# A change to a kernel

A Trainium2 kernel in Tile for eight cores. Each change is traced through the code before it is run; then its result is given, and at the end why.

## The inputs

From the reference program:

~~~python
D_MODEL = 2048
BATCH = 1
SEQ = 512
DEPTH = 1
HEAD_DIM = 128
ROPE_THETA = 10000.0
BLOCK = 128
A_PATTERNS = ((128, 1), (512, 4), (2048, 16))
A_HEADS_PER_GROUP = 4
A_GROUPS = len(A_PATTERNS)
A_HEADS = A_HEADS_PER_GROUP * A_GROUPS
A_QKV = A_HEADS * HEAD_DIM
A_OUT = A_HEADS_PER_GROUP * HEAD_DIM
B_Q_HEADS = 8
B_KV_HEADS = 2
B_GROUP = B_Q_HEADS // B_KV_HEADS
B_WINDOW = 128
B_Q = B_Q_HEADS * HEAD_DIM
B_KV = B_KV_HEADS * HEAD_DIM
IN_COLS = 3 * A_QKV + B_Q + 2 * B_KV + 2 * D_MODEL
PEER_HEADS = 8
PEER_QDIM = 256
PEER_HALF = PEER_QDIM // 2
N_KEYS = 128
N_EXPERTS = N_KEYS * N_KEYS
PEER_TOPK = 16
PEER_CHUNK = 128
PLE_DIM = 256
LN_EPS = 1e-5
DN_ALPHA = (2 * DEPTH) ** 0.25
DN_BETA = (8 * DEPTH) ** -0.25
kernel_name = "hybrid_dilated_swa_peer_deepnorm"
_drawn_inputs = setup_float32
def setup_float32(seed: int = 0) -> dict:
    key = jax.random.key(0)
    ks = jax.random.split(key, 18)
    f = jnp.float32
    def nrm(k, shape, scale):
        return jax.random.normal(k, shape, f) * scale
    return {
        "x": nrm(ks[0], (BATCH, SEQ, D_MODEL), 1.0),
        "p": nrm(ks[1], (DEPTH, BATCH, SEQ, PLE_DIM), 1.0),
        "w_in": nrm(ks[2], (DEPTH, D_MODEL, IN_COLS), D_MODEL ** -0.5),
        "sinks": nrm(ks[3], (DEPTH, B_Q_HEADS), 0.5),
        "w_branch_a": nrm(ks[4], (DEPTH, A_OUT, D_MODEL), A_OUT ** -0.5),
        "w_branch_b": nrm(ks[5], (DEPTH, B_Q, D_MODEL), B_Q ** -0.5),
        "w_out": nrm(ks[6], (DEPTH, D_MODEL, D_MODEL), DN_BETA * D_MODEL ** -0.5),
        "ln1_g": 1.0 + nrm(ks[7], (DEPTH, D_MODEL), 0.02),
        "ln1_b": nrm(ks[8], (DEPTH, D_MODEL), 0.02),
        "peer_wq": nrm(ks[9], (DEPTH, D_MODEL, PEER_HEADS * PEER_QDIM), D_MODEL ** -0.5),
        "peer_subkeys": nrm(ks[10], (DEPTH, PEER_HEADS, 2, N_KEYS, PEER_HALF), PEER_HALF ** -0.5),
        "peer_u": nrm(ks[11], (DEPTH, N_EXPERTS, D_MODEL), D_MODEL ** -0.5),
        "peer_v": nrm(ks[12], (DEPTH, N_EXPERTS, D_MODEL), DN_BETA * PEER_HEADS ** -0.5),
        "ple_gate": nrm(ks[13], (DEPTH, D_MODEL, D_MODEL), D_MODEL ** -0.5),
        "ple_proj": nrm(ks[14], (DEPTH, PLE_DIM, D_MODEL), DN_BETA * PLE_DIM ** -0.5),
        "ln2_g": 1.0 + nrm(ks[15], (DEPTH, D_MODEL), 0.02),
        "ln2_b": nrm(ks[16], (DEPTH, D_MODEL), 0.02),
    }
def setup_float32(seed=0):
    import zlib
    import numpy as np
    out = dict(_drawn_inputs(seed))
    spreads = {}
    factors = {'sinks': 8.0, 'ln2_g': 2.748, 'ln2_b': 2.901}
    for name, (base, spread) in spreads.items():
        noise = np.random.default_rng([zlib.crc32(name.encode()), seed]).standard_normal(out[name].shape)
        drawn = base * np.exp(spread * noise) if base else spread * noise
        out[name] = __import__('jax').numpy.asarray(drawn.astype(out[name].dtype))
    for name, factor in factors.items():
        out[name] = (out[name] * factor).astype(out[name].dtype)
    return out
def setup_inputs():
    return {k: jnp.asarray(v).astype(jnp.bfloat16) for k, v in setup_float32(0).items()}
~~~

## The kernel

This version passes the check below. Parts that the changes do not touch are left out, as marked.

~~~python
import numpy as np
import concourse.bass as bass
import concourse.tile as tile
from concourse import mybir
from concourse.kernels.custom_comms import mesh
BF = mybir.dt.bfloat16
F32 = mybir.dt.float32
U32 = mybir.dt.uint32
ALU = mybir.AluOpType
ACTF = mybir.ActivationFunctionType
AX = mybir.AxisListType
RG = [list(range(8))]
# ... lines 13 to 29 left out
def _tables():
    inv = 1.0 / (10000.0 ** (np.arange(0, 128, 2, dtype=np.float32) / np.float32(128)))
    tau = np.arange(512)
    nat = 2 * (tau % 256) + tau // 256
    ang = nat.astype(np.float32)[None, :] * inv.astype(np.float32)[:, None]
    c, s = np.cos(ang), np.sin(ang)
    rope = np.stack([np.concatenate([c, c], 0), np.concatenate([s, -s], 0)]).astype(np.float32)
    i = np.arange(128)
    blk = np.arange(128)
    off = 2 * (blk % 64) + blk // 64
# ... lines 40 to 46 stand in the diff
        g1o, g2o = dd % 2 == 0, dd % 8 == 0
        ok = [g0(0), g0(1), g1d, g2d, g0(-1), g0(0), g0(1), g1o, g1d, g2o, g2d]
        ma[p] = np.where(np.concatenate(ok, 1), 0.0, NEG)
    dq = off[:, None] - off[None, :]
    mb = np.where(np.concatenate([(dq + 128 >= 0) & (dq + 128 <= 127), (dq >= 0)], 1), 0.0, NEG)
# ... lines 52 to 58 stand in the diff
    import ml_dtypes
# ... lines 60 to 66 stand in the diff
    pid = nc.partition_id()
    par = pid % 2
    slot = pid // 2
    kvh = pid // 4
    x_d = ins["x"][0]
# ... lines 72 to 85 stand in the diff
                    nc.scalar.mul(out, in_, scale)
            else:
                if scale is None:
                    nc.vector.tensor_copy(out, in_)
# ... lines 90 to 96 stand in the diff
            return ps.tile([128, 8, 128], BF, name="auxt", tag="aux", bufs=2)
        def utr():
            return ps.tile([128, 8, 128], BF, name="utr", tag="utr", bufs=2)
        def b4(shape, dt, name):
            return blk.tile(shape, dt, name=name, tag="blk")
        def t8(shape, dt, name):
            return b8.tile(shape, dt, name=name, tag="b8")
        def sm2(shape, dt, name):
            return wk.tile(shape, dt, name=name, tag="t2", bufs=5)
        def a2a(out, in_):
            mesh.tile_mesh_alltoall_device(tc, out, in_, replica_groups=RG)
        def ag(out, in_):
            mesh.tile_mesh_allgather_device(tc, out, in_, "R p f -> S p R f", replica_groups=RG)
        with tc.manual_schedule(engines={mybir.EngineType.PE}):
            clock = [0.0]
            later = []
            def after(delay, cost, fn):
                later.append((clock[0] + delay, len(later), cost, fn))
            def due(limit):
                while True:
# ... lines 117 to 123 left out
            def pe(cost, fn, arrive=0.0):
                due(max(clock[0], arrive))
                clock[0] = max(clock[0], arrive)
                fn()
                clock[0] += cost
            fillers = []
            def fill():
                while any(e is not None for e in later):
                    nxt = min(e[0] for e in later if e is not None)
                    if nxt <= clock[0] or not fillers:
                        due(max(nxt, clock[0]))
                    else:
# ... lines 136 to 154 stand in the diff
                for h in range(2):
                    t = b4([128, 8, 256], BF, "wpair")
# ... lines 157 to 165 stand in the diff
            nc.scalar.dma_start(out=snk_b[:], in_=ins["sinks"][0:1, :].to_broadcast([128, 1]))
            ma = b4([128, 1408], BF, "ma")
            nc.scalar.dma_start(out=ma[:], in_=ma_d[bass.ds(par, 1), :, :].rearrange("a p t -> p (a t)"))
# ... lines 169 to 183 stand in the diff
                nc.sync.dma_start(out=lnr[n * 16:(n + 1) * 16, :], in_=ins[nm][0].rearrange("(c p) -> c p", p=128))
            wba = wk.tile([128, 4, 256], BF, name="wba", tag="ra")
            nc.sync.dma_start(out=wba[:], in_=ins["w_branch_a"][0].rearrange("(k p) c -> p k c", p=128))
            wbb = b4([128, 8, 256], BF, "wbb")
            nc.sync.dma_start(out=wbb[:], in_=ins["w_branch_b"][0].rearrange("(k p) c -> p k c", p=128))
            wo = []
            for k in range(2):
                t = b4([128, 2048], BF, "wo")
                nc.sync.dma_start(out=t[:], in_=ins["w_out"][0][k * 128:(k + 1) * 128, :])
                wo.append(t)
            xT = [t8([128, 8, 512], BF, "xT") for _ in range(2)]
            def x_block(tb):
                for h in range(2):
                    t = utr()
                    for k in range(8):
                        nc.tensor.transpose(t[:, k, :], xr[tb][:, (h * 8 + k) * 128:(h * 8 + k + 1) * 128], ident)
                    ov = xT[h][:].rearrange("p k (a m) -> p k a m", a=2)[:, :, :, tb * 64:(tb + 1) * 64]
                    evac(ov, t[:].rearrange("p k (m a) -> p k a m", a=2))
# ... lines 202 to 277 stand in the diff
                if kind == "b":
                    nc.scalar.activation(mx[:, 3:4], snk[:, 1:2], ACTF.Exp, bias=mx[:, 1:2])
                    nc.vector.tensor_tensor(mx[:, 2:3], mx[:, 2:3], mx[:, 3:4], ALU.add)
                nc.vector.reciprocal(mx[:, 2:3], mx[:, 2:3])
                def second():
                    t = auxt()
                    for m in range(n):
                        nc.tensor.transpose(t[:, m, :], pb[:, m * 128:(m + 1) * 128], ident)
                    pt = sm2([128, 7, 128], BF, "pt")
                    evac(pt[:, 0:n, :], t[:, 0:n, :])
                    def third():
                        o = aux()
                        for m in range(n):
                            nc.tensor.matmul(o[:, 0:128], pt[:, m, :], pieces[m][2], start=m == 0, stop=m == n - 1)
                        ob = wk.tile([128, 128], BF, name="ob", tag="ob")
                        nc.vector.tensor_scalar(ob[:], o[:, 0:128], mx[:, 2:3], None, ALU.mult)
                        def fourth():
                            t2 = auxt()
                            nc.tensor.transpose(t2[:, 0, :], ob[:], ident)
                            nc.scalar.copy(dst, t2[:, 0, :] if kind == "a" else t2[:, 0, :].rearrange("p (a m) -> p a m", a=2))
                            if done is not None:
                                done()
                        after(0.6 + n * 0.07, 0.07, fourth)
                    after(0.6 + n * 0.18, n * 0.07, third)
                after(1.2 + n * 0.35, n * 0.07, second)
            osA = cst.tile([128, 256], BF, name="osA")
            osB = cst.tile([128, 512], BF, name="osB")
            orA = b4([128, 8, 256], BF, "orA")
            orB = t8([128, 8, 512], BF, "orB")
            ob_v = osB[:].rearrange("p (a m) -> p a m", a=2)
# ... lines 308 to 336 stand in the diff
                st = [0]
                def part():
                    for k in range(st[0], st[0] + 4):
                        nc.tensor.matmul(q[:], gw[n](k, c), xall(k), start=k == 0, stop=k == 15)
                    st[0] += 4
                    if st[0] == 16:
                        nc.scalar.activation(sg[:, n * 2 + c, :], q[:], ACTF.Tanh, scale=0.5)
# ... lines 344 to 357 left out
            def tables():
# ... lines 359 to 362 left out
                for c in range(2):
                    nc.tensor.transpose(t[:, c, :], sk[:, c, :], ident)
                nc.scalar.copy(skT[:], t[:, 0:2, :])
            def p_table():
                t = utr()
                for tb in range(4):
                    for h in range(2):
                        nc.tensor.transpose(t[:, h * 4 + tb, :], pr[:, tb, h * 128:(h + 1) * 128], ident)
                for c in range(2):
# ... lines 372 to 396 stand in the diff
                    for c in range(16):
                        nc.tensor.matmul(st[:, 0:2 * n], ones, cat[:, c, :, :], start=c == 0, stop=c == 15)
                    mv = wk.tile([128, 3, n], F32, name="mv", tag="mv")
                    nc.vector.tensor_copy(mv[:, 0:2, :], st[:, 0:2 * n].rearrange("p (a t) -> p a t", a=2))
                    nc.vector.tensor_tensor(mv[:, 2, :], mv[:, 0, :], mv[:, 0, :], ALU.mult)
                    nc.vector.scalar_tensor_tensor(mv[:, 1, :], mv[:, 1, :], 1e-5, mv[:, 2, :], ALU.add, ALU.subtract)
                    nc.scalar.activation(mv[:, 1, :], mv[:, 1, :], ACTF.Sqrt)
                    nc.vector.reciprocal(mv[:, 1, :], mv[:, 1, :])
                    shp = [128, 16, n]
                    nc.vector.tensor_tensor(y, y, mv[:, 0:1, :].to_broadcast(shp), ALU.subtract)
                    nc.vector.tensor_tensor(y, y, mv[:, 1:2, :].to_broadcast(shp), ALU.mult)
# ... lines 408 to 414 stand in the diff
            sgv = sg[:].rearrange("p n (r t) -> p n r t", r=8)
            def branch(h, c, mg):
                hs = slice(h * 32, (h + 1) * 32)
                y = mm()
                for i in range(8):
                    nc.tensor.matmul(y[:, 256:512], wbb[:, i, c * 128:(c + 1) * 128],
                                     orB[:, i, :].rearrange("p (r t) -> p r t", r=8)[:, :, hs], start=i == 0, stop=i == 7)
                for j in range(4):
                    nc.tensor.matmul(y[:, 0:256], wba[:, j, c * 128:(c + 1) * 128], oA[:, j, :, hs], start=j == 0, stop=j == 3)
                m1 = wk.tile([128, 2, 256], BF, name="m1", tag="m1")
# ... lines 425 to 435 left out
            def mixed(h, mr):
                hs = slice(h * 32, (h + 1) * 32)
                q = aux()
                for r in range(8):
                    nc.tensor.matmul(q[:], ident, mr[:, r, :], start=r == 0, stop=r == 7)
                y = h1f[:, :, hs]
                nc.vector.scalar_tensor_tensor(y, xm[:, :, hs], ALPHA, q[:].rearrange("p (c t) -> p c t", c=16), ALU.mult, ALU.add)
                h1s = wk.tile([128, 16, 32], BF, name="h1s", tag="h1s", bufs=1)
                def cont():
# ... lines 445 to 451 stand in the diff
            tv = cst.tile([128, 4, 2, 16], F32, name="tv")
            ti = cst.tile([128, 4, 2, 16], U32, name="ti")
            bv = cst.tile([128, 4, 16], F32, name="bv")
            bi = cst.tile([128, 4, 16], U32, name="bi")
            gs = cst.tile([128, 4, 2], F32, name="gs")
            pk = cst.tile([128, 4, 3, 16], BF, name="pk")
            ksend = cst.tile([16, 3, 512], BF, name="ksend")
# ... lines 459 to 466 left out
            def queries(h):
                qT = sm2([128, 2, 256], BF, "qT")
                q = mm()
                for c in range(2):
                    for k in range(16):
                        nc.tensor.matmul(q[:, c * 256:(c + 1) * 256], wq(k, c), hk(h, k), start=k == 0, stop=k == 15)
                nc.scalar.copy(qT[:], q[:].rearrange("p (c t) -> p c t", c=2))
                after(4.2 + 1.0, 0.3, lambda: scores(h, qT))
            def scores(h, qT):
# ... lines 476 to 507 left out
                eq = wk.tile([128, 2, 32, 16], F32, name="eq", tag="w4", bufs=3)
                for c in range(2):
                    nc.vector.tensor_tensor(eq[:, c], abf[:, c, :].unsqueeze(2).to_broadcast([128, 32, 16]),
                                            iota16.unsqueeze(1).to_broadcast([128, 32, 16]), ALU.is_equal)
                    eqv = eq[:, c].rearrange("p (b k) a -> p b k a", b=2)
                    nc.vector.tensor_tensor(eqv, eqv, tif[:, :, c, :].unsqueeze(2).to_broadcast([128, 2, 16, 16]), ALU.mult)
# ... lines 514 to 520 stand in the diff
                    for c in range(3):
                        nc.tensor.transpose(t[0:16, c * 2 + tl, :], pk[:, h * 2 + tl, c, :], ident)
                nc.vector.tensor_copy(ksend[:, :, h * 256:(h + 1) * 256], t[0:16, 0:6, :].rearrange("p (c b) t -> p c (b t)", c=3))
                kr = wk.tile([128, 3, 32], BF, name="kr", tag="kr")
# ... lines 525 to 531 stand in the diff
                    nc.vector.tensor_tensor(oh[:, c], kr[:, c:c + 1, t0:t0 + 8].to_broadcast([128, 128, 8]), iota8, ALU.is_equal)
                nc.vector.tensor_tensor(oh[:, 0], oh[:, 0], kr[:, 2:3, t0:t0 + 8].to_broadcast([128, 128, 8]), ALU.mult)
                for e in range(2):
                    q = aux()
# ... lines 536 to 542 stand in the diff
                    gr[h] = g
                    for fn in on_gate[h]:
                        fn()
            def embed(c, pls):
                q = mm()
# ... lines 548 to 559 left out
            def embed_add(h, pls):
                plr = sm2([128, 8, 64], BF, "plr")
                a2a(plr[:], pls[h][:].rearrange("p s c t -> p s (c t)"))
                v = h1f[:, :, h * 32:(h + 1) * 32]
                nc.vector.scalar_tensor_tensor(v, v, 2.0 * ALPHA, plr[:].rearrange("p s (c t) -> p (s c) t", c=2), ALU.mult, ALU.add)
            on_gate = [[], []]
            def weigh(h, ec, gl):
# ... lines 567 to 574 stand in the diff
                        nc.tensor.matmul(q[:, h * 256:(h + 1) * 256], uts[ec][:, k, :], hk(h, k), start=k == 0, stop=k == 15)
                gl = wk.tile([128, 512], BF, name="gl", tag="gl", bufs=10)
                nc.scalar.activation(gl[:], q[:], ACTF.Gelu)
                for h in range(2):
                    if gr[h] is None:
                        on_gate[h].append(lambda h=h: weigh(h, ec, gl))
                    else:
                        weigh(h, ec, gl)
            for h in range(2):
                mg = wk.tile([128, 2, 256], BF, name="mg", tag="mg")
                ms = t8([128, 8, 16, 32], BF, "ms")
                mr = t8([128, 8, 512], BF, "mr")
                if h == 0:
                    fill()
                for c in range(2):
                    pe(1.6, lambda c=c: branch(h, c, mg))
                pe(1.1, fillers.pop(0)[1])
# ... lines 592 to 598 stand in the diff
            while hT[1] is None:
                nxt = min(e[0] for e in later if e is not None)
                if fillers and nxt > clock[0]:
                    cost, fn = fillers.pop(0)
                    fn()
# ... lines 604 to 610 stand in the diff
            pls = [wk.tile([128, 8, 2, 32], BF, name="pls", tag="m1") for _ in range(2)]
            due(max(hready, clock[0]))
            for c in range(2):
# ... lines 614 to 626 stand in the diff
                q = mm()
                for ci in range(4):
                    c = c4 * 4 + ci
                    for ec in range(16):
                        nc.tensor.matmul(q[:, ci * 128:(ci + 1) * 128], vt[ec][:, c * 128:(c + 1) * 128],
                                         gr[b // 2][:, :, ec, bs], start=ec == 0, stop=ec == 15)
                evac(snd[:, :, c4 * 4:(c4 + 1) * 4, :], q[:].rearrange("p (c s i) -> p s c i", c=4, s=8))
            def finish_block(b, rcv):
                q = aux()
                for r in range(8):
                    nc.tensor.matmul(q[:, 0:256], ident, rcv[:, r, :], start=r == 0, stop=r == 7)
                y2 = wk.tile([128, 16, 16], F32, name="y2", tag="mg")
                nc.vector.scalar_tensor_tensor(y2[:], h1f[:, :, b * 16:(b + 1) * 16], 0.5, q[:, 0:256].rearrange("p (c i) -> p c i", c=16), ALU.mult, ALU.add)
                h2 = wk.tile([128, 16, 16], BF, name="h2", tag="h2")
# ... lines 641 to 647 stand in the diff
                fo = wk.tile([128, 2048], BF, name="fo", tag="w4", bufs=3)
                for h in range(2):
                    t = utr()
                    for c in range(8):
                        nc.tensor.transpose(t[:, c, :], frv[:, :, h * 8 + c], ident)
                    evac(fo[:, h * 1024:(h + 1) * 1024], t[:].rearrange("p c d -> p (c d)"))
                nc.sync.dma_start(out=o_v[b, 0], in_=fo[0:64, :])
                nc.scalar.dma_start(out=o_v[b, 1], in_=fo[64:128, :])
            for b in range(4):
                snd = wk.tile([128, 8, 16, 16], BF, name="snd", tag="w4", bufs=3)
                for c4 in range(4):
# ... lines 659 to 663 stand in the diff
~~~

## The check

Each version is built for the chip and then run in the instruction-level simulator with its race detector on. The run must end, and the outputs must be finite and agree with the reference within bounds. A version can fail by a data race, a semaphore race, a deadlock, NaN or inf, wrong values, a read of memory that it has not written, or a refusal by the build. The simulator fills memory that was never written with NaN and refuses most reads of bytes that still belong to an earlier tile. Tile gives a tile its slot at its first write; tiles of one tag take their slots in the order in which the code first writes them, while other ready work may be reordered; a deadlock over slots is found when the kernel is built.

## Change 1, to the kernel above

~~~diff
--- before.py
+++ after.py
@@ -40,7 +40,7 @@
     ma = np.zeros((2, 128, 1408), np.float32)
     for p in range(2):
         def g0(rel):
-            d = (2 * i + p)[:, None] - (128 * rel + off)[None, :]
+            d = (2 * i + p)[:, None] - (128 * rel + 2 * (blk % 64) + np.where(blk < 64, p, 1 - p))[None, :]
             return (d >= 0) & (d <= 128)
         dd = i[:, None] - i[None, :]
         g1d, g2d = (dd >= 0) & (dd % 2 == 0), (dd >= 0) & (dd % 8 == 0)
@@ -52,7 +52,7 @@
     ident = np.eye(128, dtype=np.float32)
     swap = np.roll(ident, 64, axis=0)
     ones = np.full((128, 128), 1.0 / 2048, np.float32)
-    iota = np.tile(np.repeat(np.arange(128, dtype=np.float32), 8)[None, :], (128, 1))
+    iota = np.tile(np.arange(128, dtype=np.float32)[None, :], (128, 1))
     return rope, ma, mb.astype(np.float32), np.concatenate([ident, swap, ones, iota], 1)
 def kernel(tc, ins, outs):
     from contextlib import ExitStack
@@ -60,7 +60,7 @@
     nc = tc.nc
     bf = ml_dtypes.bfloat16
     rope_np, ma_np, mb_np, c_np = _tables()
-    rope_d = nc.inline_tensor(rope_np, name="rope_tab")
+    rope_d = nc.inline_tensor(rope_np.astype(bf), name="rope_tab")
     ma_d = nc.inline_tensor(ma_np.astype(bf), name="mask_a")
     mb_d = nc.inline_tensor(mb_np.astype(bf), name="mask_b")
     c_d = nc.inline_tensor(c_np.astype(bf), name="consts")
@@ -72,14 +72,14 @@
     w_d = ins["w_in"][0]
     with ExitStack() as es:
         cst = es.enter_context(tc.tile_pool(name="cst", bufs=1))
-        blk = es.enter_context(tc.tile_pool(name="blk", bufs=19))
+        blk = es.enter_context(tc.tile_pool(name="blk", bufs=20))
         b8 = es.enter_context(tc.tile_pool(name="b8", bufs=6))
         wk = es.enter_context(tc.tile_pool(name="wk", bufs=2))
         ps = es.enter_context(tc.tile_pool(name="ps", bufs=2, space=bass.MemoryType.PSUM))
         flip = [0]
-        def evac(out, in_, scale=None):
+        def evac(out, in_, scale=None, act=False):
             flip[0] += 1
-            if flip[0] % 2:
+            if act or flip[0] % 2:
                 if scale is None:
                     nc.scalar.copy(out, in_)
                 else:
@@ -90,7 +90,7 @@
                 else:
                     nc.vector.tensor_scalar(out, in_, scale, None, ALU.mult)
         def mm():
-            return ps.tile([128, 512], F32, name="mm", tag="mm", bufs=2)
+            return ps.tile([128, 512], F32, name="mm", tag="mm", bufs=4)
         def aux():
             return ps.tile([128, 512], F32, name="aux", tag="aux", bufs=2)
         def auxt():
@@ -136,19 +136,26 @@
                         cost, fn = fillers.pop(0)
                         fn()
                         clock[0] += cost
-            cc = cst.tile([128, 1408], BF, name="cc")
+            cc = cst.tile([128, 512], BF, name="cc")
             nc.scalar.dma_start(out=cc[:], in_=c_d[:, :])
-            ident, swap, ones = (cc[:, i * 128:(i + 1) * 128] for i in range(3))
-            iota8 = cc[:, 384:1408].rearrange("p (i t) -> p i t", t=8)
+            ident, swap, ones, iota = (cc[:, i * 128:(i + 1) * 128] for i in range(4))
             xr = []
             for tb in range(4):
                 t = b4([128, 2048], BF, "xr")
                 nc.sync.dma_start(out=t[:], in_=x_d[tb * 128:(tb + 1) * 128, :])
                 xr.append(t)
+            wqd = []
+            v = w_d[:, bass.ds(pid * 512, 512)].rearrange("(k p) c -> p k c", p=128)
+            for h in range(4):
+                t = b4([128, 4, 512], BF, "wqd")
+                nc.sync.dma_start(out=t[:], in_=v[:, h * 4:(h + 1) * 4, :])
+                wqd.append(t)
             def load_mat(col):
                 t = b4([128, 16, 128], BF, "wm")
                 nc.sync.dma_start(out=t[:], in_=w_d[:, bass.ds(col, 128)].rearrange("(k p) c -> p k c", p=128))
                 return t
+            w_sn = load_mat(4096 + pid * 128 + kvh * 1024)
+            w_qB = load_mat(4608 + pid * 128)
             def load_pair(dram):
                 res = []
                 v = dram.rearrange("(k p) c -> p k c", p=128)
@@ -157,9 +164,10 @@
                     nc.sync.dma_start(out=t[:], in_=v[:, h * 8:(h + 1) * 8, :])
                     res.append(t)
                 return lambda k, c: res[k // 8][:, k % 8, c * 128:(c + 1) * 128]
-            rp = t8([128, 2, 768], F32, "rp")
+            rp = b4([128, 2, 1024], BF, "rp")
             nc.scalar.dma_start(out=rp[:, :, 0:512], in_=rope_d[:, :, :].rearrange("a p t -> p a t"))
             nc.scalar.dma_start(out=rp[:, :, 512:768], in_=rope_d[:, :, bass.ds(par * 256, 256)].rearrange("a p t -> p a t"))
+            nc.scalar.dma_start(out=rp[:, :, 768:1024], in_=rope_d[:, :, bass.ds(256 - par * 256, 256)].rearrange("a p t -> p a t"))
             mb = cst.tile([128, 256], BF, name="mb")
             nc.scalar.dma_start(out=mb[:], in_=mb_d[:, :])
             snk_b = cst.tile([128, 1], BF, name="snk_b")
@@ -169,15 +177,6 @@
             snk = cst.tile([128, 2], F32, name="snk")
             nc.vector.tensor_scalar(snk[:, 0:1], snk_b[:], 1.0 / SCALE, None, ALU.mult)
             nc.vector.tensor_copy(snk[:, 1:2], snk_b[:])
-            wm = {}
-            order = [("kB", 5632 + kvh * 128), ("vB", 5888 + kvh * 128), ("qB", 4608 + pid * 128)]
-            for g in range(3):
-                col = g * 512 + slot * 128
-                order += [(f"kA{g}", 1536 + col), (f"vA{g}", 3072 + col), (f"qA{g}", col)]
-            arrive = {}
-            for i, (nm, col) in enumerate(order):
-                wm[nm] = load_mat(col)
-                arrive[nm] = 12.0 + 3.25 * i
             gw = [load_pair(w_d[:, bass.ds(6144 + n * 2048 + pid * 256, 256)]) for n in range(2)]
             lnr = cst.tile([64, 128], BF, name="lnr")
             for n, nm in enumerate(("ln1_g", "ln1_b", "ln2_g", "ln2_b")):
@@ -202,76 +201,110 @@
             for tb in range(4):
                 pe(1.1, lambda tb=tb: x_block(tb), 4.5 + 1.7 * tb)
             xm = cst.tile([128, 16, 64], BF, name="xm")
-            xo = t8([128, 16, 256], BF, "xo")
-            for h in range(2):
-                nc.vector.tensor_copy(xo[:, h * 8:(h + 1) * 8, :], xT[h][:, :, bass.ds(par * 256, 256)])
             for h in range(2):
                 nc.vector.tensor_copy(xm[:, h * 8:(h + 1) * 8, :], xT[h][:, :, bass.ds(pid * 64, 64)])
+            iot = cst.tile([128, 128, 8], BF, name="iot")
+            nc.vector.tensor_copy(iot[:], iota.unsqueeze(2).to_broadcast([128, 128, 8]))
+            iota8 = iot[:]
             def xall(k):
                 return xT[k // 8][:, k % 8, :]
-            def to_blocks(dst, src):
-                nc.scalar.copy(dst.rearrange("p (b a m) -> p a b m", b=4, a=2), src.rearrange("p (a b m) -> p a b m", b=4, a=2))
-            def project(w, own):
-                n = 256 if own else 512
+            zs = t8([128, 8, 512], BF, "zs")
+            zr = t8([128, 8, 512], BF, "zr")
+            zsn = cst.tile([128, 512], BF, name="zsn")
+            zrn = t8([128, 8, 512], BF, "zrn")
+            def quad(j):
                 q = mm()
                 for k in range(16):
-                    nc.tensor.matmul(q[:, 0:n], w[:, k, :], xo[:, k, :] if own else xall(k), start=k == 0, stop=k == 15)
-                return q
-            def roped(nm, own):
-                n = 256 if own else 512
-                tab = rp[:, :, 512:768] if own else rp[:, :, 0:512]
-                o = cst.tile([128, n], BF, name=nm)
-                def first():
-                    q = project(wm[nm], own)
-                    a = wk.tile([128, 2, 512], BF, name="ra", tag="ra")
-                    nc.vector.tensor_tensor(a[:, 0, 0:n], q[:, 0:n], tab[:, 0, :], ALU.mult)
-                    nc.vector.tensor_tensor(a[:, 1, 0:n], q[:, 0:n], tab[:, 1, :], ALU.mult)
-                    def second():
+                    nc.tensor.matmul(q[:], wqd[k // 4][:, k % 4, j * 128:(j + 1) * 128], xall(k), start=k == 0, stop=k == 15)
+                nc.scalar.copy(zs[:, 2 * j, :], q[:])
+                nc.vector.tensor_copy(zs[:, 2 * j + 1, 0:256], q[:, 256:512])
+                nc.vector.tensor_copy(zs[:, 2 * j + 1, 256:512], q[:, 0:256])
+            def single(w, dst):
+                q = mm()
+                for k in range(16):
+                    nc.tensor.matmul(q[:], w[:, k, :], xall(k), start=k == 0, stop=k == 15)
+                nc.scalar.copy(dst, q[:])
+            zq = cst.tile([128, 512], BF, name="zq")
+            for j in range(4):
+                pe(4.2, lambda j=j: quad(j), 11.0 + 2.0 * j)
+            a2a(zr[:], zs[:])
+            pe(4.2, lambda: single(w_sn, zsn[:]), 19.0)
+            ag(zrn[:], zsn[:])
+            pe(4.2, lambda: single(w_qB, zq[:]), 22.0)
+            def blocks(ap):
+                return ap.rearrange("p (b a m) -> p a b m", b=4, a=2)
+            def halves(ap):
+                return ap.rearrange("p (a b m) -> p a b m", a=2, b=4)
+            def roped(src, tab, dst, in_blocks):
+                n, w = src.shape[1], src.shape[2]
+                a = wk.tile([128, 2, 768], BF, name="ra", tag="ra")
+                for e in range(2):
+                    nc.vector.tensor_tensor(a[:, e, 0:n * w].rearrange("p (n w) -> p n w", n=n), src,
+                                            tab[:, e:e + 1, :].to_broadcast([128, n, w]), ALU.mult)
+                def second():
+                    for c0 in range(0, n * w, 512):
+                        m = min(512, n * w - c0)
                         r = aux()
-                        nc.tensor.matmul(r[:, 0:n], ident, a[:, 0, 0:n], start=True, stop=False)
-                        nc.tensor.matmul(r[:, 0:n], swap, a[:, 1, 0:n], start=False, stop=True)
-                        if own:
-                            nc.scalar.copy(o[:], r[:, 0:n])
+                        nc.tensor.matmul(r[:, 0:m], ident, a[:, 0, c0:c0 + m], start=True, stop=False)
+                        nc.tensor.matmul(r[:, 0:m], swap, a[:, 1, c0:c0 + m], start=False, stop=True)
+                        if in_blocks:
+                            nc.scalar.copy(blocks(dst), halves(r[:]))
                         else:
-                            to_blocks(o[:], r[:])
-                    after(n * 0.0082 + 1.6, n * 0.001, second)
-                pe(n * 0.0082, first, arrive[nm])
-                return o
-            def values(nm, own):
-                nb = 2 if own else 4
-                o = cst.tile([128, nb, 128], BF, name=nm)
-                if own:
-                    def first():
-                        q = mm()
-                        for b in range(nb):
-                            for k in range(16):
-                                nc.tensor.matmul(q[:, b * 128:(b + 1) * 128], xo[:, k, b * 128:(b + 1) * 128], wm[nm][:, k, :], start=k == 0, stop=k == 15)
-                        nc.scalar.copy(o[:], q[:, 0:nb * 128].rearrange("p (b c) -> p b c", b=nb))
-                    pe(2.1, first, arrive[nm])
-                    return o
-                def first():
-                    q = project(wm[nm], False)
-                    v_ = sm2([128, 512], BF, "v_")
-                    to_blocks(v_[:], q[:])
-                    def second():
-                        t = auxt()
-                        for b in range(4):
-                            nc.tensor.transpose(t[:, b, :], v_[:, b * 128:(b + 1) * 128], ident)
-                        nc.scalar.copy(o[:], t[:, 0:4, :])
-                    after(4.2 + 1.0, 0.3, second)
-                pe(4.2, first, arrive[nm])
-                return o
+                            nc.scalar.copy(dst[:, c0:c0 + m], r[:, 0:m])
+                after(1.3, n * w * 0.001, second)
+            def tokens_major(src, n, o):
+                t = auxt()
+                for b in range(n):
+                    nc.tensor.transpose(t[:, b, :], src[:, b * 128:(b + 1) * 128], ident)
+                nc.scalar.copy(o[:], t[:, 0:n, :])
+            tab_t, tab_o, tab_ox = rp[:, :, 0:512], rp[:, :, 512:768], rp[:, :, 512:1024]
+            qB = cst.tile([128, 512], BF, name="qB")
+            kB = cst.tile([128, 512], BF, name="kB")
+            vB = cst.tile([128, 4, 128], BF, name="vB")
+            qAt = cst.tile([128, 768], BF, name="qAt")
+            kA0 = cst.tile([128, 512], BF, name="kA0")
+            kA12 = cst.tile([128, 512], BF, name="kA12")
+            vA0 = cst.tile([128, 4, 128], BF, name="vA0")
+            vA1 = cst.tile([128, 2, 128], BF, name="vA1")
+            vA2 = cst.tile([128, 2, 128], BF, name="vA2")
+            zf = zrn[:].rearrange("p r t -> p (r t)")
+            def consume_a():
+                roped(zr[:, 3:4, :], tab_ox, kA0[:], True)
+                roped(zr[:, 0:3, 0:256], tab_o, qAt[:], False)
+                roped(zr[:, 4:6, 0:256], tab_o, kA12[:], False)
+                v_ = sm2([128, 512], BF, "v_")
+                nc.vector.tensor_copy(blocks(v_[:]), halves(zr[:, 6, :]))
+                after(1.5, 0.3, lambda: tokens_major(v_[:], 4, vA0))
+                after(0.5, 0.15, lambda: tokens_major(zr[:, 7, 0:256], 2, vA1))
+            def consume_b():
+                roped(zq[:].unsqueeze(1), tab_t, qB[:], True)
+                kz = sm2([128, 512], BF, "kz")
+                nc.vector.tensor_copy(kz[:], zf[:, bass.ds(2048 + kvh * 512, 512)])
+                roped(kz[:].unsqueeze(1), tab_t, kB[:], True)
+                v_ = sm2([128, 512], BF, "v_")
+                vz = sm2([128, 512], BF, "vz")
+                nc.vector.tensor_copy(vz[:], zf[:, bass.ds(3072 + kvh * 512, 512)])
+                nc.vector.tensor_copy(blocks(v_[:]), halves(vz[:]))
+                after(2.5, 0.3, lambda: tokens_major(v_[:], 4, vB))
+                v2 = sm2([128, 256], BF, "v2")
+                nc.vector.tensor_copy(v2[:], zf[:, bass.ds(pid * 256, 256)])
+                after(2.5, 0.15, lambda: tokens_major(v2[:], 2, vA2))
             def nat(t, b):
                 return t[:, b * 128:(b + 1) * 128]
             def attend(kind, pieces, mask, init, dst, done=None):
                 n = len(pieces)
                 w = n * 128
-                s = ps.tile([128, 1024], F32, name="s", tag="s", bufs=1)
-                for m, (ql, kr, _) in enumerate(pieces):
-                    nc.tensor.matmul(s[:, m * 128:(m + 1) * 128], ql, kr, start=True, stop=True)
                 sm = wk.tile([128, 896], F32, name="sm", tag="w4", bufs=3)
-                mx = wk.tile([128, 4], F32, name="mx", tag="mx")
-                nc.vector.tensor_tensor_reduce(sm[:, 0:w], s[:, 0:w], mask, 1.0, init, ALU.add, ALU.max, mx[:, 0:1])
+                mx = wk.tile([128, 5], F32, name="mx", tag="mx")
+                for c0 in range(0, n, 4):
+                    s = mm()
+                    m1 = min(n, c0 + 4)
+                    for m in range(c0, m1):
+                        nc.tensor.matmul(s[:, (m - c0) * 128:(m - c0 + 1) * 128], pieces[m][0], pieces[m][1], start=True, stop=True)
+                    last = m1 == n
+                    sl = slice(c0 * 128, m1 * 128)
+                    nc.vector.tensor_tensor_reduce(sm[:, sl], s[:, 0:(m1 - c0) * 128], mask[:, sl], 1.0, init if c0 == 0 else mx[:, 4:5],
+                                                   ALU.add, ALU.max, mx[:, 0:1] if last else mx[:, 4:5])
                 nc.vector.tensor_scalar(mx[:, 1:2], mx[:, 0:1], -SCALE, None, ALU.mult)
                 pb = sm2([128, 896], BF, "pb")
                 nc.scalar.activation(pb[:, 0:w], sm[:, 0:w], ACTF.Exp, bias=mx[:, 1:2], scale=SCALE, accum_out=mx[:, 2:3])
@@ -308,29 +341,24 @@
             def attend_b(b):
                 pcs = [(nat(qB, b), nat(kB, kb), vB[:, kb, :]) for kb in ((b - 1, b) if b else (0,))]
                 attend("b", pcs, mb[:, (0 if b else 128):256], snk[:, 0:1], ob_v[:, :, b * 64:(b + 1) * 64],
-                       (lambda: ag(orB[:], osB[:])) if b == 3 else None)
+                       (lambda: (ag(orB[:], osB[:]), after(4.0, 0.0, lambda: None))) if b == 3 else None)
             def attend_a(u):
                 sl = slice(u * 128, (u + 1) * 128)
-                pcs = [(qA[0][:, sl], nat(kA[0], kb), vA[0][:, kb, :]) for kb in ((1, 2, 3) if u else (0, 1))]
+                pcs = [(qAt[:, sl], nat(kA0, kb), vA0[:, kb, :]) for kb in ((1, 2, 3) if u else (0, 1))]
                 for g in (1, 2):
                     for kb in range(u + 1):
-                        pcs.append((qA[g][:, sl], kA[g][:, kb * 128:(kb + 1) * 128], vA[g][:, kb, :]))
+                        qo, ko = g * 256, (g - 1) * 256
+                        pcs.append((qAt[:, qo + u * 128:qo + (u + 1) * 128], kA12[:, ko + kb * 128:ko + (kb + 1) * 128], (vA1 if g == 1 else vA2)[:, kb, :]))
                 attend("a", pcs, ma[:, 512:1408] if u else ma[:, 0:512], -3e38, osA[:, sl],
-                       (lambda: (ag(orA[:], osA[:]), after(6.5, 0.0, lambda: None))) if u else None)
-            kB = roped("kB", False)
-            vB = values("vB", False)
-            qB = roped("qB", False)
-            kA, vA, qA = [], [], []
-            for g in range(3):
-                own = g > 0
-                kA.append(roped(f"kA{g}", own))
-                vA.append(values(f"vA{g}", own))
-                if g == 0:
-                    for b in range(4):
-                        after(0.1 + 3.0 * b, 0.2, lambda b=b: attend_b(b))
-                qA.append(roped(f"qA{g}", True))
-            after(3.2, 0.5, lambda: attend_a(0))
-            after(5.6, 0.5, lambda: attend_a(1))
+                       (lambda: ag(orA[:], osA[:])) if u else None)
+            consume_a()
+            after(2.0, 0.0, consume_b)
+            after(6.5, 0.4, lambda: attend_a(0))
+            after(8.6, 0.4, lambda: attend_b(0))
+            after(9.8, 0.6, lambda: attend_a(1))
+            after(12.0, 0.2, lambda: attend_b(1))
+            after(14.0, 0.2, lambda: attend_b(2))
+            after(16.0, 0.2, lambda: attend_b(3))
             sg = b4([128, 4, 512], BF, "sg")
             def gate(n, c):
                 q = mm()
@@ -372,25 +400,33 @@
                     for a in range(2):
                         nc.vector.tensor_copy(pT[:, c, :].rearrange("p (h a r t) -> p a r h t", h=2, a=2, r=4)[:, a],
                                               t[:, c * 4:(c + 1) * 4, :].rearrange("p r (h t a) -> p a r h t", h=2, a=2)[:, a])
-            uts = []
-            def u_load():
+            uts, urs = [], []
+            def u_fetch():
+                if len(urs) < 16:
+                    ec = len(urs)
+                    ur = b4([128, 2048], BF, "ur")
+                    nc.sync.dma_start(out=ur[:], in_=ins["peer_u"][0][ec * 128:(ec + 1) * 128, :])
+                    urs.append(ur)
+            def u_load(act=False):
                 ec = len(uts)
-                ur = wk.tile([128, 2048], BF, name="ur", tag="ur", bufs=2)
-                nc.sync.dma_start(out=ur[:], in_=ins["peer_u"][0][ec * 128:(ec + 1) * 128, :])
+                if ec < 12 or ec >= len(urs):
+                    u_fetch()
                 ut = b4([128, 16, 128], BF, "ut")
                 uts.append(ut)
                 for h in range(2):
                     t = utr()
                     for k in range(8):
-                        nc.tensor.transpose(t[:, k, :], ur[:, (h * 8 + k) * 128:(h * 8 + k + 1) * 128], ident)
-                    evac(ut[:, h * 8:(h + 1) * 8, :], t[:])
+                        nc.tensor.transpose(t[:, k, :], urs[ec][:, (h * 8 + k) * 128:(h * 8 + k + 1) * 128], ident)
+                    evac(ut[:, h * 8:(h + 1) * 8, :], t[:], act=act)
+            for _ in range(2):
+                u_fetch()
             fillers.append((0.3, tables))
             fillers.append((0.6, p_table))
             for _ in range(12):
                 fillers.append((1.1, u_load))
             def layer_norm(y, n, gi, dst, cont):
                 cat = wk.tile([128, 16, 2, n], BF, name="cat", tag="cat", bufs=1)
-                nc.scalar.copy(cat[:, :, 0, :], y)
+                nc.vector.tensor_copy(cat[:, :, 0, :], y)
                 nc.scalar.activation(cat[:, :, 1, :], y, ACTF.Square)
                 def stats():
                     st = aux()
@@ -408,7 +444,7 @@
                     nc.vector.tensor_tensor(y, y, lnp[:, gi, :].unsqueeze(2).to_broadcast(shp), ALU.mult)
                     nc.vector.tensor_tensor(dst, y, lnp[:, gi + 1, :].unsqueeze(2).to_broadcast(shp), ALU.add)
                     cont()
-                after(0.4 + 0.06 * n, 0.55, stats)
+                after(0.5 + 0.04 * n, 0.55, stats)
             h1f = cst.tile([128, 16, 64], F32, name="h1f")
             hT = [None, None]
             oA = orA[:].rearrange("p (j a) (r t) -> p j (a r) t", j=4, r=4)
@@ -445,7 +481,7 @@
                     hT[h] = t8([128, 8, 512], BF, "hT")
                     ag(hT[h][:], h1s[:].rearrange("p c t -> p (c t)"))
                     nc.vector.tensor_tensor(y, y, lnp[:, 1, :].unsqueeze(2).to_broadcast([128, 16, 32]), ALU.add)
-                    after(11.5, 4.2, lambda: queries(h))
+                    after(9.0, 4.2, lambda: queries(h))
                 layer_norm(y, 32, 0, h1s[:], cont)
             def hk(h, k):
                 return hT[h][:, :, k * 32:(k + 1) * 32]
@@ -514,7 +550,7 @@
                     idf = wk.tile([128, 32], F32, name="idf", tag="idf")
                     nc.vector.tensor_reduce(idf[:], eq[:, c], AX.X, ALU.add)
                     nc.vector.tensor_copy(pk[:, hb, c, :], idf[:].rearrange("p (b k) -> p b k", b=2))
-                after(17.0 if h == 0 else 22.0, 0.4, lambda: pack(h))
+                after(16.0 if h == 0 else 20.0, 0.4, lambda: pack(h))
             def pack(h):
                 t = auxt()
                 for tl in range(2):
@@ -525,7 +561,7 @@
                 mesh.tile_mesh_alltoall_device(tc, kr[:], ksend[:, :, h * 256:(h + 1) * 256], "R k c (S t) -> S (R k) c t", replica_groups=RG)
                 gsd = t8([128, 8, 16, 32], BF, "gsd")
                 for t0 in range(0, 32, 8):
-                    after(6.5 + t0 * 0.28, 0.6, lambda t0=t0: one_hot(h, t0, kr, gsd))
+                    after((16.0 if h == 0 else 14.0) + t0 * 0.3, 0.6, lambda t0=t0: one_hot(h, t0, kr, gsd))
             def one_hot(h, t0, kr, gsd):
                 oh = wk.tile([128, 2, 128, 8], BF, name="oh", tag="w4", bufs=3)
                 for c in range(2):
@@ -536,7 +572,7 @@
                     for i in range(4):
                         nc.tensor.matmul(q[:, i * 128:(i + 1) * 128], oh[:, 1, :, e * 4 + i], oh[:, 0, :, e * 4 + i], start=True, stop=True)
                     a = t0 + e * 4
-                    evac(gsd[:].rearrange("p s l t -> p (s l) t")[:, :, a:a + 4], q[:].rearrange("p (t i) -> p i t", t=4))
+                    evac(act=True, out=gsd[:].rearrange("p s l t -> p (s l) t")[:, :, a:a + 4], in_=q[:].rearrange("p (t i) -> p i t", t=4))
                 if t0 == 24:
                     g = t8([128, 8, 16, 32], BF, "gr")
                     a2a(g[:].rearrange("p s l t -> p s (l t)"), gsd[:].rearrange("p s l t -> p s (l t)"))
@@ -567,8 +603,6 @@
                 gv = gr[h][:, :, ec, :]
                 nc.vector.tensor_tensor(gv, gv, gl[:, h * 256:(h + 1) * 256].rearrange("p (r t) -> p r t", r=8), ALU.mult)
             def expert(ec):
-                while len(uts) <= ec:
-                    u_load()
                 q = mm()
                 for h in range(2):
                     for k in range(16):
@@ -592,7 +626,7 @@
                 for c2 in range(8):
                     pe(0.55, lambda c2=c2: w_out_part(c2, mg, ms))
                 a2a(mr[:], ms[:].rearrange("p s c t -> p s (c t)"))
-                after(9.0, 2.1, lambda h=h, mr=mr: mixed(h, mr))
+                after(5.2, 2.1, lambda h=h, mr=mr: mixed(h, mr))
             pj = cst.tile([128, 2, 256], BF, name="pj")
             nc.sync.dma_start(out=pj[:], in_=ins["ple_proj"][0].rearrange("(k p) c -> p k c", p=128))
             pg = load_pair(ins["ple_gate"][0])
@@ -604,7 +638,7 @@
                     clock[0] += cost
                 else:
                     due(max(nxt, clock[0]))
-            hready = clock[0] + 9.5
+            hready = clock[0] + 8.0
             while fillers:
                 cost, fn = fillers.pop(0)
                 pe(cost, fn)
@@ -614,13 +648,23 @@
                 pe(4.8, lambda c=c: embed(c, pls), hready)
             for h in range(2):
                 embed_add(h, pls)
+            vt = []
+            def v_fetch():
+                ec = len(vt)
+                if ec < 16:
+                    t = b4([128, 2048], BF, "vt")
+                    nc.sync.dma_start(out=t[:], in_=ins["peer_v"][0][ec * 128:(ec + 1) * 128, :])
+                    vt.append(t)
             for ec in range(16):
-                pe(4.2 if ec < len(uts) else 5.3, lambda ec=ec: expert(ec))
-            vt = []
-            for ec in range(16):
-                t = b4([128, 2048], BF, "vt")
-                nc.sync.dma_start(out=t[:], in_=ins["peer_v"][0][ec * 128:(ec + 1) * 128, :])
-                vt.append(t)
+                if len(uts) < 16:
+                    u_fetch()
+                    if ec >= 1:
+                        pe(1.1, lambda: u_load(True))
+                else:
+                    v_fetch()
+                pe(4.2, lambda ec=ec: expert(ec))
+            while len(vt) < 16:
+                v_fetch()
             o_v = outs[0][0].rearrange("(r4 b i a) d -> b a r4 i d", r4=4, b=4, i=16, a=2)
             def v_part(b, c4, snd):
                 bs = slice((b % 2) * 16, (b % 2) * 16 + 16)
@@ -641,7 +685,7 @@
                 def cont():
                     fr = wk.tile([128, 8, 256], BF, name="fr", tag="w4", bufs=3)
                     ag(fr[:], h2[:].rearrange("p i c -> p (i c)"))
-                    after(8.0, 1.1, lambda: write_block(b, fr))
+                    after(6.2, 1.1, lambda: write_block(b, fr))
                 layer_norm(y2[:], 16, 2, h2[:].rearrange("p i c -> p c i"), cont)
             def write_block(b, fr):
                 frv = fr[:].rearrange("p r (i c) -> p (r i) c", c=16)
@@ -659,5 +703,5 @@
                     pe(4.25, lambda c4=c4: v_part(b, c4, snd))
                 rcv = wk.tile([128, 8, 256], BF, name="rcv", tag="w4", bufs=3)
                 a2a(rcv[:], snd[:].rearrange("p s c i -> p s (c i)"))
-                after(4.5, 0.6, lambda b=b, rcv=rcv: finish_block(b, rcv))
+                after(3.6, 0.6, lambda b=b, rcv=rcv: finish_block(b, rcv))
             fill()
~~~

### Trace

1. The diff in order.
- `_tables`: the `g0` key offset gets own parity first; `iota` shrinks to 128 columns; `rope_d` becomes bf16.
- Pools: `blk` 19→20; `mm` 2→4 banks; tag `s` (2 banks) and tag `ur` go; `evac` gets `act`.
- `cc` becomes 512 columns, `iot` is new; `wqd`, `w_sn`, `w_qB` replace twelve `wm` tiles; `rp` moves from `b8` to `blk`.
- `quad`/`single` fill `zs`, `zsn`, `zq`; one `a2a` and one `ag` give `zr`, `zrn`; `consume_a`/`consume_b` rope and transpose.
- `attend` runs in chunks of four pieces in `mm` banks, with `mx[:, 4:5]` as carry.
- `u_fetch`, `u_load`, `v_fetch` use tag `blk`; the expert loop is rebuilt; many `after` delays change; one `cat` copy moves to VectorE.

2. Banks. Before: mm 2 + aux 2 + utr 2 + `s` 2 = 8. After: 4 + 2 + 2 = 8, and `s[:, 0:512]` F32 is one 2 KiB bank. The Trainium skill's PSUM page allows one bank per matmul; four pieces × 128 columns fill exactly one. Each piece is a single matmul with start and stop, so clearing written-bits costs nothing.

3. Does every core get the right columns? Core r multiplies columns r·512 onward, heads j=0..3. Cores 0–2 hold Q groups, 3–5 K groups, 6–7 V groups 0 and 1. `zs[:, 2j]` and `zs[:, 2j+1]` go to cores with `slot` j. `w_sn` starts at `4096 + pid * 128 + kvh * 1024`: pid 0 → 4096 (V group 2), pid 3 → 4480, pid 4 → 5632 (kB0), pid 5 → 5760, pid 6 → 5888 (vB0), pid 7 → 6016, ending at 6144. Reads: kB at 2048+kvh·512 is row 4+kvh; vB is row 6+kvh; `pid * 256` is row `slot`, half `par`. All agree.

4. Does the half swap match mask and rope? Odd destinations receive columns 256:512 first, so the first 256 are own parity everywhere. `tab_ox` joins the own table (512:768) with the other one (768:1024, start 256−par·256). `kA0` and `v_` go through `blocks`/`halves`, giving 64 own then 64 other keys per block. The mask has `np.where(blk < 64, p, 1 - p)`, the same order. `vA2` is cut from an unswapped row at half `par`: own tokens. Closed.

5. Shapes in `roped`. n·w is 512 for `kA0`, 768 for `qAt`, 512 for `kA12`; `a` holds 768. The 768 case loops c0=0 (m=512) and c0=512 (m=256). `qAt` slices go to 512+256=768; `kA12` to 256+256=512. Operands are bf16 in SBUF starting at partition 0, legal for VectorE; matmuls go to PSUM.

6. Could tag `ra` (2 slots) deadlock, with `wba` holding one until the last `branch`? Three `roped` calls put three tiles through one slot. Tile 2 waits for `second` of tile 1; PE emits the three `second`s in order, all at +1.3, and the first needs only tile 1. `consume_b` comes after them in emission. No cycle.

7. Are keys and values written before attention in PE order? Taking about 1.05 per gate part, the three `second`s end near 4.0, `consume_b` runs near 4.3, its `second`s fall due at 5.6 and its `tokens_major` at 6.8. `attend_a(0)` at 6.5 precedes the `vA2` transposes. Its scores read only `qAt`, `kA0`, `kA12`; the `vA2` read is in `third`, due about 10.4. `attend_b(0)` at 8.6 follows `qB`/`kB`. Closed by the delays.

8. The chunked reduction, u=1: seven pieces, chunk 0 covers 0:512 with init −3e38 into `mx[:, 4:5]`; chunk 1 covers 512:896, init `mx[:, 4:5]`, into `mx[:, 0:1]`. With n=4 or less the first chunk is last. The carry crosses two VectorE instructions, where the vector page warns of stale reads without a wait, but it is a tracked tile region, so a wait is emitted. A `gate` may hold one `mm` bank across parts while attends take others; slots come from a free pool, and each attend bank is freed by a VectorE read that needs no later PE work.

9. Tag `blk`, 20 slots. xr 4, wqd 4, wm 2, rp, ma, gw 4, wbb, wo 2 make 19; the first ten are freed by PE work emitted before `fill()`. Then two `ur`, sg, orA and the `ut`s. Most `u_load`s come after `w_out_part` of h=1, when wbb, wo, sg and orA are free. The twelfth leaves 12 `ut` + `ur12`, `ur13`, plus pg 2 and wq 2: 18 at most in printed lines. Some allocations may stand in left-out lines 344–357 and 459–466.

10. Expert loop. ec=0 fetches `ur14`; ec=1 fetches `ur15` and loads ut12; ec=4 loads ut15; ec=5 to 15 fetch eleven `vt`, the tail five more. Live peak is about 17 without wq, and each later `ut` frees a `ur`. At ec=5 five `ut` are free, so `vt0` fits. `expert(12)` finds its tile, so dropping `while len(uts) <= ec` is covered.

11. Tag `gl` has 10 slots, held until both `gr` exist. From hT[1], by the delays alone: 9.0 + 5.2 + 20 + 14 + 7.2 ≈ 55 to the last `one_hot`; experts start near 24. That leaves about 31, or six to eight experts at 4.2 to 5.3. On these delays that is below ten, so PE likely reaches the final `one_hot`.

12. Tags `w4` and `b8`. A block tail takes 3.6 + 1.1 + 6.2 ≈ 11 by its delays against 17 per block, and each callback runs only at a later `pe`, so the order is snd, rcv, next snd, fr, next rcv, fo; at most three live. `b8`: xT 2, zs, zr, zrn, orB are six; `ms` reuses zs after its exchange, `mr` reuses zr after `consume_a`.

13. Fillers. Are all gate parts done before `branch` reads `sg`? The gate costs are in left-out lines, so this stays open.

14. Space: blk +4096, ra +2048, iot +2048, zsn and zq +2048, cc −1792, ur −8192: about +256 bytes per partition. `iota8` keeps its [128, 128, 8] shape through `iot`.

15. Forecast: no printed line shows a fault. The riskiest new access is the odd core's swapped `zr` half, closed by the `np.where(blk < 64, p, 1 - p)` mask and `tab_ox`. What remains is the filler count and hidden `blk` tiles. A pass is the likelier result.

Verdict before the run: it passes the check (chance of passing: 77 in 100).

### Result

The version deadlocked.

~~~text
concourse.bass_interp.DeadlockException: Deadlock detected!
Tile mx_529 (needed by I-535, InstCustomDveAnt from kernel.py::306) is waiting for a slot of tag 'mx' (without tag= or offset=, a tile's tag is its name) of pool 'wk' (bufs=2); all of that tag's slots are held by mx_492, mx_518.
If the tiles on a line above must be live at the same time, raise bufs= for their tag or give some of them another tag.
Core 0, ins I-540, InstCustomDveAnt from kernel.py::306 deadlocked waiting for instruction I-535, InstCustomDveAnt from kernel.py::306 to complete in instruction I-540
Core 0, ins I-541, InstTensorScalarPtr from kernel.py::308 deadlocked waiting for instruction I-540, InstCustomDveAnt from kernel.py::306 to complete in instruction I-541
Core 0, ins I-543, InstActivation from kernel.py::310 deadlocked waiting for instruction I-540, InstCustomDveAnt from kernel.py::306 to complete in instruction I-543
Core 0, ins I-543, InstActivation from kernel.py::310 deadlocked waiting for instruction I-535, InstCustomDveAnt from kernel.py::306 to complete in instruction I-543
Core 0, ins I-543, InstActivation from kernel.py::310 deadlocked waiting for instruction I-541, InstTensorScalarPtr from kernel.py::308 to complete in instruction I-543
Core 0, ins I-544, InstReciprocal from kernel.py::314 deadlocked waiting for instruction I-543, InstActivation from kernel.py::310 to complete in instruction I-544
Core 0, ins I-555, InstTensorCopy from kernel.py::84 deadlocked waiting for instruction I-543, InstActivation from kernel.py::310 to start in instruction I-555
Core 0, ins I-561, InstCustomDveAnt from kernel.py::306 deadlocked waiting for instruction I-535, InstCustomDveAnt from kernel.py::306 to start in instruction I-561
Core 0, ins I-562, InstTensorScalarPtr from kernel.py::308 deadlocked waiting for instruction I-561, InstCustomDveAnt from kernel.py::306 to complete in instruction I-562
Core 0, ins I-562, InstTensorScalarPtr from kernels/kernel
~~~

## Trying a fix

All lines belong to core 0; the list is cut. `attend_a(1)` alone has two reductions at line 306, I-535 and I-540; I-535 needs `mx_529`. The holders `mx_492` and `mx_518` fit `attend_a(0)` and `attend_b(0)`, freed only by `third`, which reads `mx[:, 2:3]`. I-555, an `evac` copy into `pt`, most likely in `second` of `attend_a(0)`, waits for I-543 to start, because `pb` of `attend_a(1)` comes earlier in tag `t2`. I-543 needs I-535, I-535 needs that `third`, and `third` needs `pt`: a cycle. The new starts 6.5, 8.6, 9.8 set it off. I-561, the next attend, is also emitted before that `third`, so three slots would be too few. Six slots cover all six calls and keep the new schedule.

~~~diff
--- before.py
+++ after.py
@@ -296,5 +296,5 @@
                 w = n * 128
                 sm = wk.tile([128, 896], F32, name="sm", tag="w4", bufs=3)
-                mx = wk.tile([128, 5], F32, name="mx", tag="mx")
+                mx = wk.tile([128, 5], F32, name="mx", tag="mx", bufs=6)
                 for c0 in range(0, n, 4):
                     s = mm()
~~~

With six slots no reduction waits for a `third`. Four more slots of 20 bytes, padded to 32, add 128 bytes per partition. In tag `t2` each call holds one `pb` or `pt`; five slots suffice if the first `third` precedes `attend_b(3)`. `sm` is freed by `Exp`, without later PE work. The risks are `ob` and `aux` when several `third`s bunch, and the later tags `blk`, `b8` and `gl`, partly in left-out lines. A pass is somewhat likelier. Chance of passing: 62 in 100.

The patched version passed the check.

The run confirms that six `mx` slots are enough for the build and the simulator; the patched version was not run on a chip. The patch cures the fault and keeps the new starts, for 128 bytes per partition. "Three slots would be too few" was not tried by any run. Tying I-555 to the `pt` of `attend_a(0)` remains a reading of the numbering.

## Why change 1 failed

Tile writes the tiles of one tag first in the order in which the code writes them, as the rules of the check say. A full tag is therefore a deadlock when the work that frees a slot stands behind the waiting work in another tag. Before the change the `attend_b` calls stood 3.0 apart with delays of at most 2.86 up to `third`, and two `attend_a` calls followed, so nominally two slots sufficed.

On a chip. The build stops while the instructions are being ordered, so no program exists and nothing reaches a chip.

The trace in hindsight. Step 8 is the false step. It says each attend bank "is freed by a VectorE read that needs no later PE work". That read is the reduction, whose output `mx` needs a slot, and a slot is freed only after the PE matmuls of a `third`. No step counted tag `mx`, though step 8 treated the tile's new fifth column. So step 15's "no printed line shows a fault" is false as well: the `mx` line, the two slots of pool `wk` and the delays are all printed.

Step 7 had some of the numbers, `attend_b(0)` at 8.6 and `third` of `attend_a(0)` at about 10.4, but never set them against `attend_a(1)` at 9.8 in the diff. It used them only for keys and values, and took the delays as exact although a callback can run late. On nominal times the `second` of `attend_a(0)`, at 9.1, still precedes 9.8, but a slip of 0.7 reverses that; the printed ids suggest it did.

Step 14's sum of 256 bytes recounts correctly; the patched version adds 128 to it and still builds.

To carry over. When a change respaces `after` callbacks, count for each small tag how many tiles lie between first write and last read, against `bufs`. Then check whether the work that frees one needs a tile of another tag whose first write comes later in code order than the waiting chain's.
